# A change to a kernel

A Trainium2 kernel in Tile for eight cores. Each change is traced through the code before it is run; then its result is given, and at the end why.

## The inputs

From the reference program:

~~~python
D_MODEL = 1024
BATCH = 1
SEQ = 512
DEPTH = 2
CONV_CH = D_MODEL // 2
CONV_WIDTH = 31
DIFF_HEADS = 4
DIFF_HEAD_DIM = (D_MODEL // 2) // DIFF_HEADS // 2
DIFF_QK = 2 * DIFF_HEADS * DIFF_HEAD_DIM
DIFF_V = DIFF_HEADS * 2 * DIFF_HEAD_DIM
ROPE_THETA = 500000.0
ROT_DIM = DIFF_HEAD_DIM // 4
GDN_HEADS = 4
GDN_HEAD_DIM = (D_MODEL // 2) // GDN_HEADS
GDN_W = GDN_HEADS * GDN_HEAD_DIM
GDN_CONV = 4
GDN_CHUNK = 64
FOX_HEADS = 4
FOX_HEAD_DIM = (D_MODEL // 2) // FOX_HEADS
FOX_W = FOX_HEADS * FOX_HEAD_DIM
Q_BLOCK = 128
D_FF = ((8 * D_MODEL + 3 * 256 - 1) // (3 * 256)) * 256
EVEN_IN = 2 * CONV_CH + 2 * DIFF_QK + DIFF_V
ODD_IN = 4 * GDN_W + 2 * GDN_HEADS + 3 * FOX_W + FOX_HEADS
MIX_W = CONV_CH + DIFF_V
kernel_name = 'hybrid_conformer_diffattn_gdn_fox'
~~~

The reference program's inputs, by name, type and shape, before any split over the cores:

~~~text
x: bfloat16 [1, 512, 1024]
mix_norm_w: bfloat16 [2, 1024]
ffn_norm_w: bfloat16 [2, 1024]
final_norm_w: bfloat16 [1024]
w_in_even: bfloat16 [1, 1024, 2560]
conv_w: bfloat16 [1, 31, 512]
conv_b: bfloat16 [1, 512]
conv_ln_w: bfloat16 [1, 512]
conv_ln_b: bfloat16 [1, 512]
lambda_q1: bfloat16 [1, 64]
lambda_k1: bfloat16 [1, 64]
lambda_q2: bfloat16 [1, 64]
lambda_k2: bfloat16 [1, 64]
diff_subln_w: bfloat16 [1, 128]
gdn_conv_w: bfloat16 [1, 4, 1536]
w_in_odd: bfloat16 [1, 1024, 3596]
gdn_a_log: bfloat16 [1, 4]
gdn_dt_bias: bfloat16 [1, 4]
gdn_norm_w: bfloat16 [1, 128]
fox_forget_bias: bfloat16 [1, 4]
w_out: bfloat16 [2, 1024, 1024]
w_gate: bfloat16 [2, 1024, 2816]
w_up: bfloat16 [2, 1024, 2816]
w_down: bfloat16 [2, 2816, 1024]
~~~

## The kernel

This version passes the check below. Parts that the changes do not touch are left out, as marked.

~~~python
import numpy as np
import ml_dtypes
from concourse import mybir, bass
AF = mybir.ActivationFunctionType
OP = mybir.AluOpType
BF = mybir.dt.bfloat16
F32 = mybir.dt.float32
X = mybir.AxisListType.X
G8 = [list(range(8))]
ALL = ("core_a", "core_b", "hbm")
def input_shard_spec():
    return {
        "x": (None, ALL, None),
        "w_gate": (None, None, ALL),
        "w_up": (None, None, ALL),
        "w_down": (None, ALL, None),
    }
def _consts():
    p = np.arange(128)
    f = {}
    b = {}
    b["ident"] = np.eye(128)
    b["onesD"] = np.full((128, 128), 1 / 1024)
    b["dup"] = (p[:, None] % 64 == p[None, :] % 64) * 1.0
    b["ones512"] = np.full((128, 128), 1 / 512)
    b["ones128"] = np.full((128, 128), 1 / 128)
    b["cmask"] = np.where(p[None, :] <= p[:, None], 0.0, -1e9)
    sq = np.zeros((128, 64))
    pq = np.zeros((128, 64))
    sk = np.zeros((128, 64))
    pk = np.zeros((128, 64))
    for d in range(64):
        sq[d, d] = 1
        sk[64 + d, d] = 1
    for d in range(8):
        pq[d, d + 8] = 1
        pq[d + 8, d] = 1
        pk[64 + d, d + 8] = 1
        pk[64 + d + 8, d] = 1
    b["selq"], b["permq"], b["selk"], b["permk"] = sq, pq, sk, pk
    b["ropec"] = None
    b["ropes"] = None
    b["ones1"] = np.ones((128, 128))
    lo = p[:, None] > p[None, :]
    m8 = (lo & (p[:, None] // 8 == p[None, :] // 8)) * 1.0
    b["m8"], b["m8t"] = m8, m8.T
    for l in (8, 16, 32):
        m = ((p[:, None] // (2 * l) == p[None, :] // (2 * l)) & (p[:, None] % (2 * l) >= l) & (p[None, :] % (2 * l) < l)) * 1.0
        b["mt%d" % l] = m.T
    same = p[:, None] // 64 == p[None, :] // 64
    f["tri64"] = (same & (p[:, None] <= p[None, :])) * 1.0
    f["blk64"] = same * 1.0
    f["dmask"] = np.where(same & (p[:, None] <= p[None, :]), 0.0, -1e9)
    f["triones"] = np.concatenate([(p[:, None] <= p[None, :]) * 1.0, np.ones((128, 384))], 1)
    f["id2"] = np.eye(128)[:, :2]
    f["ind"] = np.stack([p < 64, p >= 64], 1) * 1.0
    pos = np.arange(512, dtype=np.float32)
    inv = (1.0 / (np.float32(500000.0) ** (np.arange(8, dtype=np.float32) / np.float32(8)))).astype(np.float32)
    ang = (pos[:, None] * inv[None, :]).astype(np.float32)
    C = np.ones((128, 512))
    S = np.zeros((128, 512))
    for half in (0, 64):
        for d in range(8):
            C[half + d] = C[half + 8 + d] = np.cos(ang[:, d])
            S[half + d] = np.sin(ang[:, d])
            S[half + 8 + d] = -np.sin(ang[:, d])
    C[:64] *= 0.125
    S[:64] *= 0.125
    b["ropec"], b["ropes"] = C, S
    return b, f
def kernel(tc, ins, outs):
    nc = tc.nc
    V, A, P, T, SY = nc.vector, nc.scalar, nc.gpsimd, nc.tensor, nc.sync
    out = outs[0]
    pid = nc.partition_id()
    h4 = pid % 4
    hi = pid // 4
    def cat(d, dtype, name):
        offs, o = {}, 0
        for k, v in d.items():
            offs[k] = (o, v.shape[1])
            o += v.shape[1]
        arr = np.ascontiguousarray(np.concatenate(list(d.values()), 1).astype(dtype))
        return offs, arr, o
    bd, fd = _consts()
    boff, barr, bn = cat(bd, ml_dtypes.bfloat16, "cb")
    foff, farr, fn = cat(fd, np.float32, "cf")
    cuts = [0, boff["dup"][0], boff["ropec"][0], boff["ones1"][0], bn]
    cbd = [nc.inline_tensor(np.ascontiguousarray(barr[:, a:b_]), name="cb_tab%d" % i) for i, (a, b_) in enumerate(zip(cuts, cuts[1:]))]
    cf_d = nc.inline_tensor(farr, name="cf_tab")
    fac_d = nc.inline_tensor(np.array([[1, 0], [0, -1]] * 4, np.float32), name="fac_tab")
    with tc.sbuf_pool(name="w", bufs=1) as wp, tc.sbuf_pool(name="s", bufs=1) as sp0, tc.psum_pool(name="ps", bufs=8) as pp:
        pools = [sp0]
        class _Top:
            def tile(self, *a, **k):
                return pools[-1].tile(*a, **k)
        sp = _Top()
        class scratch:
            def __init__(self, name):
                self.g = tc.sbuf_pool(name=name, bufs=1)
            def __enter__(self):
                pools.append(self.g.__enter__())
            def __exit__(self, *e):
                pools.pop()
                return self.g.__exit__(*e)
        def ps(shape=(128, 512), dt=F32):
            return pp.tile(list(shape), dt, tag="p", name="p")
        with tc.manual_schedule(engines={mybir.EngineType.Activation, mybir.EngineType.Pool}):
            xs = sp.tile([64, 1024], BF, name="xs")
            SY.dma_start(out=xs[:], in_=ins["x"][0])
            cbt = [wp.tile([128, b_ - a_], BF, name="cb%d" % i) for i, (a_, b_) in enumerate(zip(cuts, cuts[1:]))]
            A.dma_start(out=cbt[0][:], in_=cbd[0][:, :])
            stg0 = sp.tile([8, 128], BF, name="stg0")
            A.dma_start(out=stg0[:], in_=ins["mix_norm_w"][0].rearrange("(r p) -> r p", p=128))
            stg = sp.tile([96, 128], BF, name="stg")
            V.memset(stg[:], 0.0)
            wev = wp.tile([128, 8, 512], BF, tag="win", name="wev")
            wi = ins["w_in_even"][0].rearrange("(c p) n -> p c n", p=128)
            def ld(dst, base, n):
                SY.dma_start(out=dst, in_=wi[:, :, bass.ds(base, n)])
            ld(wev[:, :, 0:64], pid * 64 + 1024, 64)
            ld(wev[:, :, 64:128], pid * 64 + 1536, 64)
            ld(wev[:, :, 384:512], (pid // 2) * 128 + 2048, 128)
            ld(wev[:, :, 256:320], pid * 64 + 512, 64)
            ld(wev[:, :, 128:192], pid * 64, 64)
            SY.dma_start(out=cbt[1][:], in_=cbd[1][:, :])
            SY.dma_start(out=cbt[2][:], in_=cbd[2][:, :])
            cols = {}
            row = 0
            def vec(name, ap, n):
                nonlocal row
                SY.dma_start(out=stg[row : row + n, :], in_=ap)
                cols[name] = row
                row += n
            r8 = lambda a: a.rearrange("(r p) -> r p", p=128)
            cols.update(cw=64, cvb=80)
            for s in range(2):
                n = 16 - s
                SY.dma_start(out=stg[64 : 64 + n, 64 * s : 64 * s + 64], in_=ins["conv_w"][0, s : s + 2 * n - 1 : 2, bass.ds(pid * 64, 64)])
                SY.dma_start(out=stg[80:81, 64 * s : 64 * s + 64], in_=ins["conv_b"][:, bass.ds(pid * 64, 64)])
            SY.dma_start(out=stg[0:16, :], in_=ins["mix_norm_w"][:, :].rearrange("l (r p) -> (l r) p", p=128))
            SY.dma_start(out=stg[16:32, :], in_=ins["ffn_norm_w"][:, :].rearrange("l (r p) -> (l r) p", p=128))
            cols.update(mix0=0, mix1=8, ffn0=16, ffn1=24)
            row = 32
            vec("fin", r8(ins["final_norm_w"][:]), 8)
            vec("clnw", r8(ins["conv_ln_w"][0]), 4)
            vec("clnb", r8(ins["conv_ln_b"][0]), 4)
            vec("subln", ins["diff_subln_w"][:, :], 1)
            vec("gnorm", ins["gdn_norm_w"][:, :], 1)
            for t in range(3):
                vec("sc%d" % t, ins["gdn_conv_w"][0, :, bass.ds(h4 * 128 + 512 * t, 128)], 4)
            assert row <= 64
            lamv = sp.tile([128, 4, 64], BF, name="lamv")
            facr = sp.tile([128, 2], F32, name="facr")
            hp = sp.tile([128, 3], BF, name="hp")
            cf = wp.tile([128, fn], F32, name="cf")
            def late_loads():
                for i, k in enumerate(["lambda_q1", "lambda_k1", "lambda_q2", "lambda_k2"]):
                    SY.dma_start(out=lamv[:, i, :], in_=ins[k][0].partition_broadcast(128))
                SY.dma_start(out=facr[:], in_=fac_d[bass.ds(pid, 1), :][0].partition_broadcast(128))
                SY.dma_start(out=hp[:, 0:1], in_=ins["gdn_a_log"][0, bass.ds(h4, 1)].partition_broadcast(128))
                SY.dma_start(out=hp[:, 1:2], in_=ins["gdn_dt_bias"][0, bass.ds(h4, 1)].partition_broadcast(128))
                SY.dma_start(out=hp[:, 2:3], in_=ins["fox_forget_bias"][0, bass.ds(h4, 1)].partition_broadcast(128))
            def cB(k):
                o, n = boff[k]
                i = max(j for j in range(4) if cuts[j] <= o)
                return cbt[i][:, o - cuts[i] : o - cuts[i] + n]
            def cF(k):
                o, n = foff[k]
                return cf[:, o : o + n]
            ident = cB("ident")
            wout = [None, None]
            wg = [wp.tile([128, 8, 352], BF, name="wg%d" % l) for l in range(2)]
            wu = [wp.tile([128, 8, 352], BF, name="wu%d" % l) for l in range(2)]
            wd = [wp.tile([128, 3, 1024], BF, name="wd%d" % l) for l in range(2)]
            wsm = wp.tile([128, 8, 2], BF, name="wsm")
            DEP = mybir.DependencyInfo(mybir.DependencyClass.Sync, mybir.DependencyReason.DATA)
            wq = []
            def wload(dst, src):
                d = SY.dma_start(out=dst, in_=src)
                for prev in wq[-2:-1]:
                    tc.add_manual_dep(d.ins, prev.ins.name, DEP, reason="weight stream depth")
                if gate and gate[0] is not None:
                    tc.add_manual_dep(d.ins, gate[0].ins.name, DEP, reason="weight stream gate")
                wq.append(d)
            gate = []
            def load_out(l):
                wout[l] = wp.tile([128, 8, 1024], BF, tag="wout", name="wout%d" % l)
                src = ins["w_out"][l].rearrange("(c p) n -> p c n", p=128)
                for j in range(4):
                    wload(wout[l][:, 2 * j : 2 * j + 2, :], src[:, 2 * j : 2 * j + 2, :])
            def load_ffn(l):
                for j in range(2):
                    c = slice(4 * j, 4 * j + 4)
                    wload(wg[l][:, c, :], ins["w_gate"][l].rearrange("(c p) n -> p c n", p=128)[:, c, :])
                    wload(wu[l][:, c, :], ins["w_up"][l].rearrange("(c p) n -> p c n", p=128)[:, c, :])
                wload(wd[l][:, 0:2, :], ins["w_down"][l, 0:256, :].rearrange("(c p) n -> p c n", p=128))
                wload(wd[l][0:96, 2, :], ins["w_down"][l, 256:352, :])
            vc = wp.tile([128, 96], F32, name="vc")
            A.preload_act_table_set("natural_log_exp_and_others")
            def col(k, i=0):
                c = cols[k] + i
                return vc[:, c : c + 1]
            def colb(k, n, w):
                c = cols[k]
                return vc[:, c : c + n].unsqueeze(2).to_broadcast([128, n, w])
            vc0 = wp.tile([128, 8], F32, name="vc0")
            pst0 = ps((128, 8), BF)
            T.transpose(pst0[:], stg0[:], ident[0:8, 0:8])
            V.tensor_copy(vc0[:], pst0[:])
            ss2 = sp.tile([64, 2], F32, name="ss2")
            st_ = scratch("st")
            st_.__enter__()
            jk = sp.tile([64, 1024], BF, name="jk")
            A.activation(jk[:, 0:512], xs[:, 0:512], AF.Square, accum_out=ss2[:, 0:1])
            V.tensor_tensor(jk[:, 512:1024], xs[:, 512:1024], xs[:, 512:1024], op=OP.mult)
            V.reduce_sum(ss2[:, 1:2], jk[:, 512:1024], axis=X)
            rs0 = sp.tile([64, 1], F32, name="rs0")
            V.tensor_tensor(rs0[:], ss2[:, 0:1], ss2[:, 1:2], op=OP.add)
            A.activation(rs0[:], rs0[:], AF.Ln, bias=1e-6, scale=1.0 / 1024)
            A.activation(rs0[:], rs0[:], AF.Exp, scale=-0.5)
            xh = sp.tile([64, 1024], BF, name="xh")
            V.tensor_scalar(xh[:], xs[:], rs0[:], None, op0=OP.mult)
            h0s = []
            for j in range(2):
                pst = ps((128, 4, 64), BF)
                for c in range(4):
                    T.transpose(pst[:, c, :], xh[:, (4 * j + c) * 128 : (4 * j + c) * 128 + 128], ident[0:64, 0:64])
                hT = sp0.tile([128, 4, 64], BF, tag="hT%d" % j, bufs=2, name="h0T%d" % j)
                V.tensor_tensor(hT[:], pst[:], vc0[:, 4 * j : 4 * j + 4].unsqueeze(2).to_broadcast([128, 4, 64]), op=OP.mult)
                h0s.append(hT)
            st_.__exit__(None, None, None)
            cnt = [0]
            def nm(s):
                cnt[0] += 1
                return "%s_%d" % (s, cnt[0])
            def LE():
                A.preload_act_table_set("natural_log_exp_and_others")
            def SILU():
                A.preload_act_table_set("silu_and_others")
            def rsqrt_to(dst, src, scale, eps, post=0.0):
                A.activation(dst, src, AF.Ln, bias=eps, scale=scale)
                A.activation(dst, dst, AF.Exp, bias=post, scale=-0.5)
            def warm(n, src):
                p = ps()
                for _ in range(n):
                    T.matmul(p[:, 0:256], ident, src, start=True, stop=True)
            def norm(xT, wname, keep=0):
                xw = sp.tile([128, 8, 64], F32, tag="xw", bufs=1, name=nm("xw"))
                sq = sp.tile([128, 8, 64], BF, tag="nsq", bufs=1, name=nm("sq"))
                pss = ps((128, 64))
                for j in range(2):
                    h = slice(4 * j, 4 * j + 4)
                    A.activation(sq[:, h], xT[:, h], AF.Square)
                    for c in range(4 * j, 4 * j + 4):
                        T.matmul(pss[:], cB("onesD"), sq[:, c, :], start=c == 0, stop=c == 7)
                for j in range(2):
                    h = slice(4 * j, 4 * j + 4)
                    c0 = cols[wname] + 4 * j
                    V.tensor_tensor(xw[:, h], xT[:, h], vc[:, c0 : c0 + 4].unsqueeze(2).to_broadcast([128, 4, 64]), op=OP.mult)
                rs = sp.tile([128, 64], F32, tag="nrs", bufs=1, name=nm("rs"))
                rsqrt_to(rs[:], pss[:], 1.0, 1e-6)
                hs = []
                for j in range(2):
                    hT = sp.tile([128, 4, 64], BF, tag="hT%d" % j, bufs=2, name=nm("hT"))
                    V.tensor_tensor(hT[:], xw[:, 4 * j : 4 * j + 4, :], rs[:].unsqueeze(1).to_broadcast([128, 4, 64]), op=OP.mult)
                    hs.append(hT)
                if keep:
                    warm(keep, hs[0][:].rearrange("p c f -> p (c f)"))
                return hs
            def exchange(pairs, mode):
                with tc.collective(replica_groups=G8, shared_outs=[d for d, _ in pairs], sems=len(pairs)) as cc:
                    for (d, s), sem in zip(pairs, cc.sems):
                        inc = cc.remote_dma_broadcast_einops(d, s, remote_sem=sem, **mode)
                        cc.wait_inc(sem, inc, acquire=[d])
            def allgather_h(hs):
                H = [sp.tile([128, 8, 4, 64], BF, tag="H%d" % j, bufs=2, name=nm("H")) for j in range(2)]
                exchange([(H[j][:], hs[j][:]) for j in range(2)], dict(repeat="R p c f -> S p R c f"))
                return H
            def a2a(dst, src):
                exchange([(dst, src)], dict(rearrange="R p S f -> S p R f"))
            def hk(H, c):
                return H[c // 4][:, :, c % 4, :]
            def natural(pv, name):
                vT = sp.tile([128, 512], BF, name=name + "T")
                A.copy(vT[:], pv[:])
                pt = ps((128, 4, 128), BF)
                for t in range(4):
                    T.transpose(pt[:, t, :], vT[:, 128 * t : 128 * t + 128], ident)
                v = sp.tile([128, 4, 128], BF, name=name)
                V.tensor_copy(v[:], pt[:])
                return v
            def softmax_tile(src, width, fac_ap, pfx):
                nmx = sp.tile([128, 1], F32, tag=pfx + "nm", bufs=4, name="nm")
                V.reduce_max(nmx[:], src, axis=X, negate=True)
                pe = sp.tile([128, 512], BF, tag=pfx + "pe", bufs=3, name="pe")
                sm = sp.tile([128, 1], F32, tag=pfx + "sm", bufs=4, name="sm")
                A.activation(pe[:, 0:width], src, AF.Exp, bias=nmx[:], accum_out=sm[:])
                rc = sp.tile([128, 1], F32, tag=pfx + "rc", bufs=4, name="rc")
                V.reciprocal(rc[:], sm[:])
                if fac_ap is not None:
                    V.tensor_tensor(rc[:], rc[:], fac_ap, op=OP.mult)
                pn = sp.tile([128, 512], BF, tag=pfx + "pn", bufs=4, name="pn")
                V.tensor_scalar(pn[:, 0:width], pe[:, 0:width], rc[:], None, op0=OP.mult)
                return pn
            def pv_tile(t, pn, vs, po, dst, pfx):
                w = 128 * (t + 1)
                ppt = ps((128, 512), BF)
                for kb in range(t + 1):
                    T.transpose(ppt[:, kb * 128 : kb * 128 + 128], pn[:, kb * 128 : kb * 128 + 128], ident)
                pt = sp.tile([128, 512], BF, tag=pfx + "pt", bufs=2, name="pt")
                V.tensor_copy(pt[:, 0:w], ppt[:, 0:w])
                for kb in range(t + 1):
                    T.matmul(po[:, t * 128 : t * 128 + 128], vs[:, kb, :], pt[:, kb * 128 : kb * 128 + 128], start=kb == 0, stop=kb == t)
                A.copy(dst, po[:, t * 128 : t * 128 + 128])
            warm(16, h0s[0][:].rearrange("p c f -> p (c f)"))
            H = allgather_h(h0s)
            xT = sp.tile([128, 8, 64], F32, name="xT0")
            pst = ps((128, 8, 64), BF)
            for c in range(8):
                T.transpose(pst[:, c, :], xs[:, c * 128 : c * 128 + 128], ident[0:64, 0:64])
            V.tensor_copy(xT[:], pst[:])
            V.tensor_copy(wev[:, :, 320:384], wev[:, :, 256:320])
            V.tensor_copy(wev[:, :, 192:256], wev[:, :, 128:192])
            late_loads()
            yT = sp.tile([128, 8, 64], BF, name="yT0")
            last = [None]
            def proj(H, w, lo, n=128):
                p = ps((n, 512))
                for c in range(8):
                    last[0] = T.matmul(p[:], w[:, c, lo : lo + n], hk(H, c), start=c == 0, stop=c == 7)
                return p
            with scratch("m0"):
# ... lines 334 to 338 left out
                t1 = sp.tile([128, 512], BF, name="t1")
                t2 = sp.tile([128, 512], BF, name="t2")
                V.tensor_tensor(t1[:], pqk[:], cB("ropec"), op=OP.mult)
                V.tensor_tensor(t2[:], pqk[:], cB("ropes"), op=OP.mult)
                pgat = proj(H, wev, 256)
                lp = sp.tile([128, 2, 64], F32, name="lp")
                V.tensor_tensor(lp[:], lamv[:, 0::2, :], lamv[:, 1::2, :], op=OP.mult)
                ls = sp.tile([128, 2], F32, name="ls")
                V.reduce_sum(ls[:], lp[:], axis=X)
                le = sp.tile([128, 2], F32, name="le")
                A.activation(le[:], ls[:], AF.Exp)
                lam = sp.tile([128, 1], F32, name="lam")
                V.tensor_tensor(lam[:], le[:, 0:1], le[:, 1:2], op=OP.subtract)
                fac = sp.tile([128, 1], F32, name="fac")
                V.tensor_scalar(fac[:], lam[:], 0.2, facr[:, 1:2], op0=OP.add, op1=OP.mult)
                V.tensor_tensor(fac[:], fac[:], facr[:, 0:1], op=OP.add)
                sg = sp.tile([128, 512], F32, name="sg")
                A.activation(sg[:], pgat[:], AF.Tanh, scale=0.5)
                pval = proj(H, wev, 128)
                qk = []
                for n_, k_ in enumerate(("q", "k")):
                    pr = ps((64, 512))
                    T.matmul(pr[:], cB("sel" + k_), t1[:], start=True, stop=False)
                    T.matmul(pr[:], cB("perm" + k_), t2[:], start=False, stop=True)
                    r = sp.tile([64, 512], BF, name="rope%d" % n_)
                    A.copy(r[:], pr[:])
                    qk.append(r)
                LE()
                pst = ps((128, 96), BF)
                T.transpose(pst[:], stg[:], ident[0:96, 0:96])
                V.tensor_copy(vc[:], pst[:])
                subw = wp.tile([128, 1], F32, name="subw")
                V.tensor_scalar(subw[:], col("subln"), 0.8, None, op0=OP.mult)
                cdg = wp.tile([128, 16, 128], BF, name="cdg")
                for i in range(16):
                    V.tensor_scalar(cdg[:, i, :], cB("dup"), col("cw", i), 0.5, op0=OP.mult, op1=OP.mult)
                U = sp.tile([128, 544], BF, name="U")
                P.memset(U[:, 0:32], 0.0)
                P.memset(U[64:128, 541:544], 0.0)
                P.memset(U[0:64, 542:544], 0.0)
                V.scalar_tensor_tensor(U[0:64, 30:542], sg[0:64], 1.0, pval[0:64], op0=OP.add, op1=OP.mult)
                V.scalar_tensor_tensor(U[64:128, 29:541], sg[64:128], 1.0, pval[64:128], op0=OP.add, op1=OP.mult)
                pSs = []
                for t in range(4):
                    w = 128 * (t + 1)
                    pS = ps()
                    T.matmul(pS[:, 0:w], qk[0][:, t * 128 : t * 128 + 128], qk[1][:, 0:w], start=True, stop=False)
                    T.matmul(pS[:, w - 128 : w], ident, cB("cmask"), start=False, stop=True)
                    pSs.append(pS)
                pc = ps()
                def conv_mm(i0, i1):
                    for i in range(i0, i1):
                        T.matmul(pc[:], cdg[:, i, :], U[:, 2 * i : 2 * i + 512], start=i == 0, stop=i == 15)
                pns = [softmax_tile(pSs[t][:, 0 : 128 * (t + 1)], 128 * (t + 1), fac[:], "d") for t in range(4)]
                pts = []
                def ptrans(t):
                    w = 128 * (t + 1)
                    ppt = ps((128, 512), BF)
                    for kb in range(t + 1):
                        T.transpose(ppt[:, kb * 128 : kb * 128 + 128], pns[t][:, kb * 128 : kb * 128 + 128], ident)
                    pt = sp.tile([128, 512], BF, name="dpt%d" % t)
                    V.tensor_copy(pt[:, 0:w], ppt[:, 0:w])
                    pts.append(pt)
                conv_mm(0, 16)
                cs = sp.tile([128, 8, 64], BF, name="cs")
                A.activation(cs[:], pc[:].rearrange("p (s f) -> p s f", s=8), AF.Identity, bias=col("cvb"))
                cr = sp.tile([128, 8, 64], BF, name="cr")
                a2a(cr[:], cs[:])
                pv = proj(H, wev, 384)
                vT = sp.tile([128, 512], BF, name="vT")
                A.copy(vT[:], pv[:])
                for t in range(4):
                    ptrans(t)
                pvt = ps((128, 4, 128), BF)
                for t in range(4):
                    T.transpose(pvt[:, t, :], vT[:, 128 * t : 128 * t + 128], ident)
                vs = sp.tile([128, 4, 128], BF, name="vs")
                V.tensor_copy(vs[:], pvt[:])
                ds_ = sp.tile([128, 8, 64], BF, name="ds")
                po = ps((128, 8, 64))
                for t in range(4):
                    for kb in range(t + 1):
                        T.matmul(po[:, 2 * t : 2 * t + 2], vs[:, kb, :], pts[t][:, kb * 128 : kb * 128 + 128], start=kb == 0, stop=kb == t)
                A.copy(ds_[:, 0:4], po[:, 0:4])
                V.tensor_copy(ds_[:, 4:8], po[:, 4:8])
                dr = sp.tile([128, 8, 64], BF, name="dr")
                a2a(dr[:], ds_[:])
                warm(10, ds_[:, 0:4, :].rearrange("p c f -> p (c f)"))
                pm = ps((128, 64))
                for r in range(8):
                    T.matmul(pm[:], cB("onesD"), cr[:, r, :], start=r == 0, stop=r == 7)
                xc = sp.tile([128, 4, 64], F32, name="xc")
                for s in range(2):
                    q_ = slice(64 * s, 64 * s + 64)
                    V.tensor_tensor(xc[q_], cr[q_, s::2, :], pm[q_].unsqueeze(1).to_broadcast([64, 4, 64]), op=OP.subtract)
                sqc = sp.tile([128, 4, 64], BF, name="sqc")
                A.activation(sqc[:], xc[:], AF.Square)
                pvr = ps((128, 64))
                for r in range(4):
                    T.matmul(pvr[:], cB("ones512"), sqc[:, r, :], start=r == 0, stop=r == 3)
                rsc = sp.tile([128, 64], F32, name="rsc")
                rsqrt_to(rsc[:], pvr[:], 1.0, 1e-5)
                V.tensor_tensor(xc[:], xc[:], colb("clnw", 4, 64), op=OP.mult)
                V.tensor_tensor(xc[:], xc[:], rsc[:].unsqueeze(1).to_broadcast([128, 4, 64]), op=OP.mult)
                V.tensor_tensor(xc[:], xc[:], colb("clnb", 4, 64), op=OP.add)
                sgc = sp.tile([128, 4, 64], F32, name="sgc")
                V.tensor_scalar(sgc[:], xc[:], -1.0, 40.0, op0=OP.mult, op1=OP.min)
                A.activation(sgc[:], sgc[:], AF.Exp)
                A.activation(sgc[:], sgc[:], AF.Ln, bias=1.0)
                A.activation(sgc[:], sgc[:], AF.Exp, scale=-1.0)
                V.tensor_tensor(yT[:, 0:4, :], xc[:], sgc[:], op=OP.mult)
                yd = sp.tile([128, 4, 64], F32, name="yd")
                V.tensor_tensor(yd[:], dr[:, 0::2, :], dr[:, 1::2, :], op=OP.add)
                sqd = sp.tile([128, 4, 64], BF, name="sqd")
                A.activation(sqd[:], yd[:], AF.Square)
                pd = ps((128, 4, 64))
                T.matmul(pd[:], cB("ones128"), sqd[:], start=True, stop=True)
                rsd = sp.tile([128, 4, 64], F32, name="rsd")
                rsqrt_to(rsd[:], pd[:], 1.0, 1e-6)
                V.scalar_tensor_tensor(yT[:, 4:8, :], yd[:], subw[:], rsd[:], op0=OP.mult, op1=OP.mult)
            def out_proj(l, yT, xT):
                p = [ps((128, 4, 64)) for _ in range(2)]
                def mm(kc, j):
                    for f_ in range(4):
                        fc = 4 * j + f_
                        T.matmul(p[j][:, f_, :], wout[l][:, kc, fc * 128 : fc * 128 + 128], yT[:, kc, :],
                                 start=(kc == 0 and f_ == 0), stop=(kc == 7), skip_group_check=True)
# ... lines 466 to 468 left out
                xn = sp.tile([128, 8, 64], F32, tag="xn", bufs=2, name=nm("xn"))
                for j in range(2):
                    for kc in range(4, 8):
                        mm(kc, j)
                    V.tensor_tensor(xn[:, 4 * j : 4 * j + 4], p[j][:], xT[:, 4 * j : 4 * j + 4], op=OP.add)
                return xn
            wod_ = []
            sdg = wp.tile([128, 12, 128], BF, name="sdg")
            def build_sdg():
                for i in range(12):
                    P.tensor_scalar(sdg[:, i, :], ident, col("sc%d" % (i // 4), i % 4), None, op0=OP.mult)
            def load_odd():
                SY.dma_start(out=cbt[3][:], in_=cbd[3][:, :])
                SY.dma_start(out=cf[:], in_=cf_d[:, :])
                wod = wp.tile([128, 8, 512], BF, tag="win", name="wod")
                wio = ins["w_in_odd"][0].rearrange("(c p) n -> p c n", p=128)
                for j in range(3):
                    wload(wod[:, :, 128 * j : 128 * j + 128], wio[:, :, bass.ds(h4 * 128 + hi * 2056 + 512 * j, 128)])
                wload(wod[:, :, 384:512], wio[:, :, bass.ds(h4 * 128 + 1536, 128)])
                wload(wsm[:, :, 0:1], wio[:, :, bass.ds(h4 + hi * 1544 + 2048, 1)])
                wload(wsm[:, :, 1:2], wio[:, :, bass.ds(h4 + 2052, 1)])
                load_out(1)
                wod_.append(wod)
            def ffn(l, xT):
                H = allgather_h(norm(xT, "ffn%d" % l, 16))
# ... lines 494 to 507 left out
                for i in range(3):
                    g = sp.tile([128, 512], F32, tag="gs", bufs=2, name="g")
                    A.activation(g[0 : fw[i]], pg[i][:], AF.Silu)
                    a = sp.tile([128, 512], BF, tag="act%d" % i, bufs=2, name="a")
# ... lines 512 to 514 left out
                xn = sp.tile([128, 8, 64], F32, tag="xn", bufs=2, name=nm("xn"))
                rrs = [sp.tile([128, 8, 4, 64], BF, tag="rr%d" % j, bufs=1, name=nm("rr")) for j in range(2)]
                with tc.collective(replica_groups=G8, shared_outs=[r[:] for r in rrs], sems=2) as cc:
                    for j in range(2):
                        sd = sp.tile([128, 8, 4, 64], BF, tag="sd", bufs=2, name=nm("sd"))
# ... lines 520 to 531 left out
                for j in range(2):
                    p = ps((128, 4, 64))
                    for r in range(8):
                        T.matmul(p[:], ident, rrs[j][:, r], start=r == 0, stop=r == 7)
                    V.tensor_tensor(xn[:, 4 * j : 4 * j + 4, :], p[:], xT[:, 4 * j : 4 * j + 4, :], op=OP.add)
                return xn
            xT = out_proj(0, yT, xT)
            xT = ffn(0, xT)
            H = allgather_h(norm(xT, "mix1", 16))
            ms = sp.tile([128, 8, 64], BF, name="ms")
            load_ffn(1)
            wod = wod_[0]
            def small(H, n):
                p0 = ps((n, 512))
                for c in range(8):
                    T.matmul(p0[:], wsm[:, c, 0:n], hk(H, c), start=c == 0, stop=c == 7)
                s_ = sp.tile([n, 512], F32, name="smT%d" % n)
                V.tensor_copy(s_[:], p0[:])
                p = ps((128, 4, n))
                for t in range(4):
                    T.transpose(p[:, t, :], s_[:, 128 * t : 128 * t + 128], cF("id2")[0:n, 0:n])
                return p
            def logsig(x, n, nmx):
                mn = sp.tile([128, n], F32, name=nmx + "mn")
                ab = sp.tile([128, n], F32, name=nmx + "ab")
                V.tensor_scalar(mn[:], x, 0.0, None, op0=OP.min)
                V.scalar_tensor_tensor(ab[:], mn[:], 2.0, x, op0=OP.mult, op1=OP.subtract)
                A.activation(ab[:], ab[:], AF.Exp)
                A.activation(ab[:], ab[:], AF.Ln, bias=1.0)
                V.tensor_tensor(mn[:], mn[:], ab[:], op=OP.subtract)
                return mn
            def gdn():
                sl = lambda t: slice(128 * t, 128 * t + 128)
                psm = small(H, 2)
                x2 = sp.tile([128, 8], F32, name="x2")
                V.tensor_copy(x2[:, 0:4], psm[:, :, 0])
                V.tensor_scalar(x2[:, 4:8], psm[:, :, 1], hp[:, 1:2], -1.0, op0=OP.add, op1=OP.mult)
                l2 = logsig(x2[:], 8, "g")
                be = sp.tile([128, 4], F32, name="be")
                A.activation(be[:], l2[:, 0:4], AF.Exp)
                nbe = sp.tile([128, 4], F32, name="nbe")
                V.tensor_scalar(nbe[:], be[:], -1.0, None, op0=OP.mult)
                ea = sp.tile([128, 1], F32, name="ea")
                A.activation(ea[:], hp[:, 0:1], AF.Exp)
                g = sp.tile([128, 4], F32, name="g")
# ... lines 577 to 584 left out
                gc = sp.tile([128, 4], F32, name="gc")
                V.tensor_copy(gc[:], pgc[:])
                ngc = sp.tile([128, 4], F32, name="ngc")
                V.tensor_scalar(ngc[:], pgc[:], -1.0, None, op0=OP.mult)
                kd1 = sp.tile([128, 4], F32, name="kd1")
                V.tensor_tensor(kd1[:], pgl[:], gc[:], op=OP.subtract)
                A.activation(kd1[:], kd1[:], AF.Exp)
                kdm = sp.tile([128, 4, 2], F32, name="kdm")
                V.tensor_tensor(kdm[:], kd1[:].unsqueeze(2).to_broadcast([128, 4, 2]), cF("ind").unsqueeze(1).to_broadcast([128, 4, 2]), op=OP.mult)
                eg = sp.tile([128, 4], F32, name="eg")
                A.activation(eg[:], gc[:], AF.Exp)
                egl = sp.tile([128, 4, 2], F32, name="egl")
# ... lines 597 to 600 left out
                Gm = sp.tile([128, 4, 128], F32, name="Gm")
                V.tensor_tensor(Gm[:], pG[:], cF("dmask").unsqueeze(1).to_broadcast([128, 4, 128]), op=OP.add)
                dT = sp.tile([128, 4, 128], BF, name="dT")
                for t in range(4):
                    A.activation(dT[:, t, :], Gm[:, t, :], AF.Exp, bias=ngc[:, t : t + 1])
                egr = sp.tile([128, 512], BF, name="egr")
# ... lines 607 to 609 left out
                for j in range(3):
                    r = sp.tile([128, 515], BF, name="graw%d" % j)
# ... lines 612 to 616 left out
                for j in range(3):
# ... lines 618 to 620 left out
                    s_ = sp.tile([128, 512], BF, name="gs%d" % j)
# ... lines 622 to 624 left out
                zs = sp.tile([128, 512], BF, name="zs")
# ... lines 626 to 629 left out
                for j in range(2):
                    sq = sp.tile([128, 512], BF, name="gsq%d" % j)
# ... lines 632 to 634 left out
                    rn = sp.tile([128, 512], F32, name="grn%d" % j)
                    A.activation(rn[:], p[:], AF.Ln, bias=1e-6)
                    rb = sp.tile([128, 512], BF, name="grb%d" % j)
                    A.activation(rb[:], rn[:], AF.Exp, scale=-0.5, bias=(-0.5 * float(np.log(128.0)) if j == 0 else 0.0))
                    n_ = sp.tile([128, 512], BF, name="gn%d" % j)
# ... lines 640 to 648 left out
                bT = sp.tile([128, 4, 128], BF, name="bT")
                for t in range(4):
                    V.scalar_tensor_tensor(bT[:, t, :], pKK[:, t, :], nbe[:, t : t + 1], dT[:, t, :], op0=OP.mult, op1=OP.mult)
                qkm = sp.tile([128, 4, 128], BF, name="qkm")
                V.tensor_tensor(qkm[:], pQK[:], dT[:], op=OP.mult)
                def b4(a):
                    return a.unsqueeze(1).to_broadcast([128, 4, 128])
                n0T = sp.tile([128, 4, 128], BF, name="n0T")
                V.tensor_tensor(n0T[:], bT[:], b4(cB("m8t")), op=OP.mult)
                btl = {}
                for l in (8, 16, 32):
                    btl[l] = sp.tile([128, 4, 128], BF, name="bt%d" % l)
                    P.tensor_tensor(btl[l][:], bT[:], b4(cB("mt%d" % l)), op=OP.mult)
                def mm4(terms):
                    p = ps((128, 4, 128))
                    for t in range(4):
                        for i, (l_, r_) in enumerate(terms):
                            T.matmul(p[:, t, :], ident if l_ is None else l_[:, t, :], r_[:, t, :], start=i == 0, stop=i == len(terms) - 1)
                    return p
                ev = [0]
                def cp(p, name):
                    s_ = sp.tile([128, 4, 128], BF, name=name)
                    ev[0] += 1
                    if ev[0] % 2:
                        V.tensor_copy(s_[:], p[:])
                    else:
                        A.copy(s_[:], p[:])
                    return s_
# ... lines 677 to 680 left out
                t2_ = sp.tile([128, 4, 128], BF, name="t2m")
                V.tensor_tensor(t2_[:], n0[:], b4(ident), op=OP.add)
                t2T = sp.tile([128, 4, 128], BF, name="t2mT")
# ... lines 684 to 704 left out
                vk = sp.tile([128, 4, 2, 128], BF, name="vk")
                A.copy(vk[:, :, 0, :], ptv[:])
                V.tensor_tensor(vk[:, :, 1, :], ptk[:], eg[:].unsqueeze(2).to_broadcast([128, 4, 128]), op=OP.mult)
                kd = sp.tile([128, 4, 2, 128], BF, name="kd")
                for s in range(2):
                    V.tensor_tensor(kd[:, :, s, :], ptk[:], kdm[:, :, s : s + 1].to_broadcast([128, 4, 128]), op=OP.mult)
                uw = sp.tile([128, 4, 2, 128], BF, name="uw")
# ... lines 712 to 717 left out
                mneg = sp.tile([128, 8, 128], BF, name="mneg")
# ... lines 719 to 724 left out
                qe = sp.tile([128, 512], BF, name="qe")
                P.tensor_tensor(qe[:], qn[:], egr[:], op=OP.mult)
                pqh = mm4([(uw[:, :, 1, :], qkm)])
                qh = sp.tile([128, 512], BF, name="qh")
# ... lines 729 to 732 left out
                for n in range(8):
                    t, s = n // 2, n % 2
                    if n < 7:
# ... lines 736 to 739 left out
                        nS = sp.tile([128, 128], F32, name="S32_%d" % n)
                        nb = sp.tile([128, 128], BF, name="Sb_%d" % n)
# ... lines 742 to 753 left out
                    if s == 1:
                        sq = sp.tile([128, 128], BF, name="osq%d" % t)
# ... lines 756 to 758 left out
                        rs = sp.tile([128, 128], F32, name="ors%d" % t)
                        rsqrt_to(rs[:], pr[:], 1.0, 1e-6)
                        og = sp.tile([128, 128], F32, name="og%d" % t)
                        V.tensor_tensor(og[:], po[:, t, :], rs[:], op=OP.mult)
                        V.tensor_tensor(ms[:, 2 * t : 2 * t + 2, :].rearrange("p s f -> p (s f)"), og[:], zs[:, sl(t)], op=OP.mult)
            def fox():
# ... lines 765 to 768 left out
                q = sp.tile([128, 512], BF, name="fq")
                k = sp.tile([128, 512], BF, name="fk")
# ... lines 771 to 773 left out
                x1 = sp.tile([128, 4], F32, name="fx1")
# ... lines 775 to 780 left out
                cn = sp.tile([128, 512], F32, name="cn")
                V.tensor_copy(cn[:], pcn[:])
                po = ps()
                for t in range(4):
# ... lines 785 to 788 left out
                    ss = sp.tile([128, 512], F32, tag="fss", bufs=2, name="ss")
# ... lines 790 to 798 left out
            yT = sp.tile([128, 8, 64], BF, name="yT1")
# ... lines 800 to 802 left out
            xw = sp.tile([128, 8, 64], BF, tag="xw16", name="xwf")
            sq = sp.tile([128, 8, 64], BF, tag="nsq", bufs=1, name="sqf")
# ... lines 805 to 814 left out
            rsf = sp.tile([64, 1], F32, name="rsf")
            rsqrt_to(rsf[:], pss[:], 1.0, 1e-6)
            fr = [wp.tile([64, 8, 512], BF, tag="wout" if j == 0 else "win", name="fr%d" % j) for j in range(2)]
            fo = [sp.tile([64, 512], BF, name="fo%d" % j) for j in range(2)]
# ... lines 819 to 824 left out
~~~

## The check

Each version is built for the chip and then run in the instruction-level simulator with its race detector on. The run must end, and the outputs must be finite and agree with the reference within bounds. A version can fail by a data race, a semaphore race, a deadlock, NaN or inf, wrong values, a read of memory that it has not written, or a refusal by the build. The simulator fills memory that was never written with NaN and refuses most reads of bytes that still belong to an earlier tile. Tile gives a tile its slot at its first write; tiles of one tag take their slots in the order in which the code first writes them, while other ready work may be reordered; a deadlock over slots is found when the kernel is built. The race detector takes semaphore waits and drains, with what follows from them, as order. Queue order serves between TensorE's matmuls and transposes, except in the row-tile case below; on another engine it does not order a compute instruction's write after an earlier compute instruction's read, whatever the distance. It also counts as data races, when nothing orders them, two engines on one PSUM bank and 32-partition quadrant, reads included; two matmuls from different row tiles of one tiling mode into one bank and quadrant; and two Pool instructions in which different Q7 cores both read or both write the same 16 partitions, the cores being counted from each operand's start partition. A wait on an engine's compute instruction covers its earlier compute instructions. Most reads of SBUF or PSUM bytes last written under another tensor's name are refused, padding included.

## Change 1, to the kernel above

~~~diff
--- before.py
+++ after.py
@@ -85,7 +85,7 @@
     bd, fd = _consts()
     boff, barr, bn = cat(bd, ml_dtypes.bfloat16, "cb")
     foff, farr, fn = cat(fd, np.float32, "cf")
-    cuts = [0, boff["dup"][0], boff["ropec"][0], boff["ones1"][0], bn]
+    cuts = [0, boff["ones512"][0], boff["ropec"][0], boff["ones1"][0], bn]
     cbd = [nc.inline_tensor(np.ascontiguousarray(barr[:, a:b_]), name="cb_tab%d" % i) for i, (a, b_) in enumerate(zip(cuts, cuts[1:]))]
     cf_d = nc.inline_tensor(farr, name="cf_tab")
     fac_d = nc.inline_tensor(np.array([[1, 0], [0, -1]] * 4, np.float32), name="fac_tab")
@@ -112,8 +112,13 @@
             A.dma_start(out=cbt[0][:], in_=cbd[0][:, :])
             stg0 = sp.tile([8, 128], BF, name="stg0")
             A.dma_start(out=stg0[:], in_=ins["mix_norm_w"][0].rearrange("(r p) -> r p", p=128))
-            stg = sp.tile([96, 128], BF, name="stg")
-            V.memset(stg[:], 0.0)
+            stgc = sp.tile([17, 128], BF, name="stgc")
+            V.memset(stgc[:], 0.0)
+            for s in range(2):
+                n = 16 - s
+                A.dma_start(out=stgc[0:n, 64 * s : 64 * s + 64], in_=ins["conv_w"][0, s : s + 2 * n - 1 : 2, bass.ds(pid * 64, 64)])
+                A.dma_start(out=stgc[16:17, 64 * s : 64 * s + 64], in_=ins["conv_b"][:, bass.ds(pid * 64, 64)])
+            stg = sp.tile([62, 128], BF, name="stg")
             wev = wp.tile([128, 8, 512], BF, tag="win", name="wev")
             wi = ins["w_in_even"][0].rearrange("(c p) n -> p c n", p=128)
             def ld(dst, base, n):
@@ -125,6 +130,17 @@
             ld(wev[:, :, 128:192], pid * 64, 64)
             SY.dma_start(out=cbt[1][:], in_=cbd[1][:, :])
             SY.dma_start(out=cbt[2][:], in_=cbd[2][:, :])
+            lamv = sp.tile([128, 4, 64], BF, name="lamv")
+            facr = sp.tile([128, 2], F32, name="facr")
+            hp = sp.tile([128, 3], BF, name="hp")
+            cf = wp.tile([128, fn], F32, name="cf")
+            def late_loads():
+                for i, k in enumerate(["lambda_q1", "lambda_k1", "lambda_q2", "lambda_k2"]):
+                    SY.dma_start(out=lamv[:, i, :], in_=ins[k][0].partition_broadcast(128))
+                SY.dma_start(out=facr[:], in_=fac_d[bass.ds(pid, 1), :][0].partition_broadcast(128))
+                SY.dma_start(out=hp[:, 0:1], in_=ins["gdn_a_log"][0, bass.ds(h4, 1)].partition_broadcast(128))
+                SY.dma_start(out=hp[:, 1:2], in_=ins["gdn_dt_bias"][0, bass.ds(h4, 1)].partition_broadcast(128))
+                SY.dma_start(out=hp[:, 2:3], in_=ins["fox_forget_bias"][0, bass.ds(h4, 1)].partition_broadcast(128))
             cols = {}
             row = 0
             def vec(name, ap, n):
@@ -133,11 +149,7 @@
                 cols[name] = row
                 row += n
             r8 = lambda a: a.rearrange("(r p) -> r p", p=128)
-            cols.update(cw=64, cvb=80)
-            for s in range(2):
-                n = 16 - s
-                SY.dma_start(out=stg[64 : 64 + n, 64 * s : 64 * s + 64], in_=ins["conv_w"][0, s : s + 2 * n - 1 : 2, bass.ds(pid * 64, 64)])
-                SY.dma_start(out=stg[80:81, 64 * s : 64 * s + 64], in_=ins["conv_b"][:, bass.ds(pid * 64, 64)])
+            late_loads()
             SY.dma_start(out=stg[0:16, :], in_=ins["mix_norm_w"][:, :].rearrange("l (r p) -> (l r) p", p=128))
             SY.dma_start(out=stg[16:32, :], in_=ins["ffn_norm_w"][:, :].rearrange("l (r p) -> (l r) p", p=128))
             cols.update(mix0=0, mix1=8, ffn0=16, ffn1=24)
@@ -150,17 +162,6 @@
             for t in range(3):
                 vec("sc%d" % t, ins["gdn_conv_w"][0, :, bass.ds(h4 * 128 + 512 * t, 128)], 4)
             assert row <= 64
-            lamv = sp.tile([128, 4, 64], BF, name="lamv")
-            facr = sp.tile([128, 2], F32, name="facr")
-            hp = sp.tile([128, 3], BF, name="hp")
-            cf = wp.tile([128, fn], F32, name="cf")
-            def late_loads():
-                for i, k in enumerate(["lambda_q1", "lambda_k1", "lambda_q2", "lambda_k2"]):
-                    SY.dma_start(out=lamv[:, i, :], in_=ins[k][0].partition_broadcast(128))
-                SY.dma_start(out=facr[:], in_=fac_d[bass.ds(pid, 1), :][0].partition_broadcast(128))
-                SY.dma_start(out=hp[:, 0:1], in_=ins["gdn_a_log"][0, bass.ds(h4, 1)].partition_broadcast(128))
-                SY.dma_start(out=hp[:, 1:2], in_=ins["gdn_dt_bias"][0, bass.ds(h4, 1)].partition_broadcast(128))
-                SY.dma_start(out=hp[:, 2:3], in_=ins["fox_forget_bias"][0, bass.ds(h4, 1)].partition_broadcast(128))
             def cB(k):
                 o, n = boff[k]
                 i = max(j for j in range(4) if cuts[j] <= o)
@@ -196,7 +197,7 @@
                     wload(wu[l][:, c, :], ins["w_up"][l].rearrange("(c p) n -> p c n", p=128)[:, c, :])
                 wload(wd[l][:, 0:2, :], ins["w_down"][l, 0:256, :].rearrange("(c p) n -> p c n", p=128))
                 wload(wd[l][0:96, 2, :], ins["w_down"][l, 256:352, :])
-            vc = wp.tile([128, 96], F32, name="vc")
+            vc = wp.tile([128, 62], F32, name="vc")
             A.preload_act_table_set("natural_log_exp_and_others")
             def col(k, i=0):
                 c = cols[k] + i
@@ -208,6 +209,7 @@
             pst0 = ps((128, 8), BF)
             T.transpose(pst0[:], stg0[:], ident[0:8, 0:8])
             V.tensor_copy(vc0[:], pst0[:])
+            vcc = wp.tile([128, 17], F32, name="vcc")
             ss2 = sp.tile([64, 2], F32, name="ss2")
             st_ = scratch("st")
             st_.__enter__()
@@ -313,6 +315,12 @@
                 for kb in range(t + 1):
                     T.matmul(po[:, t * 128 : t * 128 + 128], vs[:, kb, :], pt[:, kb * 128 : kb * 128 + 128], start=kb == 0, stop=kb == t)
                 A.copy(dst, po[:, t * 128 : t * 128 + 128])
+            pst = ps((128, 17), BF)
+            T.transpose(pst[:], stgc[:], ident[0:17, 0:17])
+            V.tensor_copy(vcc[:], pst[:])
+            cdg = wp.tile([128, 16, 128], BF, name="cdg")
+            for i in range(16):
+                V.tensor_scalar(cdg[:, i, :], cB("dup"), vcc[:, i : i + 1], 0.5, op0=OP.mult, op1=OP.mult)
             warm(16, h0s[0][:].rearrange("p c f -> p (c f)"))
             H = allgather_h(h0s)
             xT = sp.tile([128, 8, 64], F32, name="xT0")
@@ -322,7 +330,6 @@
             V.tensor_copy(xT[:], pst[:])
             V.tensor_copy(wev[:, :, 320:384], wev[:, :, 256:320])
             V.tensor_copy(wev[:, :, 192:256], wev[:, :, 128:192])
-            late_loads()
             yT = sp.tile([128, 8, 64], BF, name="yT0")
             last = [None]
             def proj(H, w, lo, n=128):
@@ -341,17 +348,6 @@
                 V.tensor_tensor(t1[:], pqk[:], cB("ropec"), op=OP.mult)
                 V.tensor_tensor(t2[:], pqk[:], cB("ropes"), op=OP.mult)
                 pgat = proj(H, wev, 256)
-                lp = sp.tile([128, 2, 64], F32, name="lp")
-                V.tensor_tensor(lp[:], lamv[:, 0::2, :], lamv[:, 1::2, :], op=OP.mult)
-                ls = sp.tile([128, 2], F32, name="ls")
-                V.reduce_sum(ls[:], lp[:], axis=X)
-                le = sp.tile([128, 2], F32, name="le")
-                A.activation(le[:], ls[:], AF.Exp)
-                lam = sp.tile([128, 1], F32, name="lam")
-                V.tensor_tensor(lam[:], le[:, 0:1], le[:, 1:2], op=OP.subtract)
-                fac = sp.tile([128, 1], F32, name="fac")
-                V.tensor_scalar(fac[:], lam[:], 0.2, facr[:, 1:2], op0=OP.add, op1=OP.mult)
-                V.tensor_tensor(fac[:], fac[:], facr[:, 0:1], op=OP.add)
                 sg = sp.tile([128, 512], F32, name="sg")
                 A.activation(sg[:], pgat[:], AF.Tanh, scale=0.5)
                 pval = proj(H, wev, 128)
@@ -364,20 +360,23 @@
                     A.copy(r[:], pr[:])
                     qk.append(r)
                 LE()
-                pst = ps((128, 96), BF)
-                T.transpose(pst[:], stg[:], ident[0:96, 0:96])
-                V.tensor_copy(vc[:], pst[:])
-                subw = wp.tile([128, 1], F32, name="subw")
-                V.tensor_scalar(subw[:], col("subln"), 0.8, None, op0=OP.mult)
-                cdg = wp.tile([128, 16, 128], BF, name="cdg")
-                for i in range(16):
-                    V.tensor_scalar(cdg[:, i, :], cB("dup"), col("cw", i), 0.5, op0=OP.mult, op1=OP.mult)
                 U = sp.tile([128, 544], BF, name="U")
                 P.memset(U[:, 0:32], 0.0)
                 P.memset(U[64:128, 541:544], 0.0)
                 P.memset(U[0:64, 542:544], 0.0)
                 V.scalar_tensor_tensor(U[0:64, 30:542], sg[0:64], 1.0, pval[0:64], op0=OP.add, op1=OP.mult)
                 V.scalar_tensor_tensor(U[64:128, 29:541], sg[64:128], 1.0, pval[64:128], op0=OP.add, op1=OP.mult)
+                lp = sp.tile([128, 2, 64], F32, name="lp")
+                V.tensor_tensor(lp[:], lamv[:, 0::2, :], lamv[:, 1::2, :], op=OP.mult)
+                ls = sp.tile([128, 2], F32, name="ls")
+                V.reduce_sum(ls[:], lp[:], axis=X)
+                le = sp.tile([128, 2], F32, name="le")
+                A.activation(le[:], ls[:], AF.Exp)
+                lam = sp.tile([128, 1], F32, name="lam")
+                V.tensor_tensor(lam[:], le[:, 0:1], le[:, 1:2], op=OP.subtract)
+                fac = sp.tile([128, 1], F32, name="fac")
+                V.tensor_scalar(fac[:], lam[:], 0.2, facr[:, 1:2], op0=OP.add, op1=OP.mult)
+                V.tensor_tensor(fac[:], fac[:], facr[:, 0:1], op=OP.add)
                 pSs = []
                 for t in range(4):
                     w = 128 * (t + 1)
@@ -401,29 +400,19 @@
                     pts.append(pt)
                 conv_mm(0, 16)
                 cs = sp.tile([128, 8, 64], BF, name="cs")
-                A.activation(cs[:], pc[:].rearrange("p (s f) -> p s f", s=8), AF.Identity, bias=col("cvb"))
+                A.activation(cs[:], pc[:].rearrange("p (s f) -> p s f", s=8), AF.Identity, bias=vcc[:, 16:17])
                 cr = sp.tile([128, 8, 64], BF, name="cr")
                 a2a(cr[:], cs[:])
+                pst = ps((128, 62), BF)
+                T.transpose(pst[:], stg[:], ident[0:62, 0:62])
+                V.tensor_copy(vc[:], pst[:])
+                subw = wp.tile([128, 1], F32, name="subw")
+                V.tensor_scalar(subw[:], col("subln"), 0.8, None, op0=OP.mult)
                 pv = proj(H, wev, 384)
                 vT = sp.tile([128, 512], BF, name="vT")
                 A.copy(vT[:], pv[:])
                 for t in range(4):
                     ptrans(t)
-                pvt = ps((128, 4, 128), BF)
-                for t in range(4):
-                    T.transpose(pvt[:, t, :], vT[:, 128 * t : 128 * t + 128], ident)
-                vs = sp.tile([128, 4, 128], BF, name="vs")
-                V.tensor_copy(vs[:], pvt[:])
-                ds_ = sp.tile([128, 8, 64], BF, name="ds")
-                po = ps((128, 8, 64))
-                for t in range(4):
-                    for kb in range(t + 1):
-                        T.matmul(po[:, 2 * t : 2 * t + 2], vs[:, kb, :], pts[t][:, kb * 128 : kb * 128 + 128], start=kb == 0, stop=kb == t)
-                A.copy(ds_[:, 0:4], po[:, 0:4])
-                V.tensor_copy(ds_[:, 4:8], po[:, 4:8])
-                dr = sp.tile([128, 8, 64], BF, name="dr")
-                a2a(dr[:], ds_[:])
-                warm(10, ds_[:, 0:4, :].rearrange("p c f -> p (c f)"))
                 pm = ps((128, 64))
                 for r in range(8):
                     T.matmul(pm[:], cB("onesD"), cr[:, r, :], start=r == 0, stop=r == 7)
@@ -436,6 +425,20 @@
                 pvr = ps((128, 64))
                 for r in range(4):
                     T.matmul(pvr[:], cB("ones512"), sqc[:, r, :], start=r == 0, stop=r == 3)
+                pvt = ps((128, 4, 128), BF)
+                for t in range(4):
+                    T.transpose(pvt[:, t, :], vT[:, 128 * t : 128 * t + 128], ident)
+                vs = sp.tile([128, 4, 128], BF, name="vs")
+                V.tensor_copy(vs[:], pvt[:])
+                ds_ = sp.tile([128, 8, 64], BF, name="ds")
+                po = ps((128, 8, 64))
+                for t in range(4):
+                    for kb in range(t + 1):
+                        T.matmul(po[:, 2 * t : 2 * t + 2], vs[:, kb, :], pts[t][:, kb * 128 : kb * 128 + 128], start=kb == 0, stop=kb == t)
+                A.copy(ds_[:, 0:4], po[:, 0:4])
+                V.tensor_copy(ds_[:, 4:8], po[:, 4:8])
+                dr = sp.tile([128, 8, 64], BF, name="dr")
+                a2a(dr[:], ds_[:])
                 rsc = sp.tile([128, 64], F32, name="rsc")
                 rsqrt_to(rsc[:], pvr[:], 1.0, 1e-5)
                 V.tensor_tensor(xc[:], xc[:], colb("clnw", 4, 64), op=OP.mult)
~~~

### Trace

1. The hunks in order.
 - `cuts[1]` moves from `dup` to `ones512`: `cbt[0]` and `cbt[1]` change width.
 - New `stgc` [17,128] BF, a V memset, four DMAs on the A queue with `pid`; `stg` shrinks to [62,128] and loses its memset.
 - `lamv`, `facr`, `hp`, `cf`, `late_loads` move up; `late_loads()` now runs before the `stg` loads; the `cw`/`cvb` columns and their SY loads go.
 - `vc` becomes [128,62]; new `vcc` [128,17] F32 in `wp`.
 - Before the first `warm(16,...)`: a transpose of `stgc` into PSUM tag `p`, a copy to `vcc`, and the `cdg` build.
 - The `lp`..`fac` chain moves behind `U`; the `vc` transpose and `subw` move behind `a2a(cr[:], cs[:])`; the conv bias reads `vcc[:, 16:17]`.
 - `pvt`..`a2a(dr[:], ds_[:])` moves behind `pvr`; `warm(10,...)` is dropped.

2. Constant tables. The dictionary order gives `ident` 0, `onesD` 128, `dup` 256, `ones512` 384, and `ropec` later (its key is set to None before `ones1`, so its place holds). `cuts` begins 0, 384. `cB("dup")` has o=256, picks j=0 and yields `cbt[0][:, 256:384]`. `cB("ones512")` has o=384, picks j=1 and yields columns 0:128 of `cbt[1]`. `cbt[0]` is loaded whole by `A.dma_start(out=cbt[0][:], in_=cbd[0][:, :])` with the same cuts. `dup` is thus written before the earlier `cdg` build reads it, in the tile that is named.

3. Is every byte of `stgc` written? The memset covers all 17 rows. For s=0, n=16: rows 0..15, columns 0:64, source slice 0:31:2, 16 taps. For s=1, n=15: rows 0..14, columns 64:128, source 1:30:2, 15 taps. Row 15, columns 64:128, keeps zero, as the 31-tap filter needs. Row 16 gets `conv_b` in both halves. Memset and DMAs overlap, so Tile orders the DMAs behind it; the DMAs are mutually disjoint. The memset has no predecessor, so the A queue, although in manual order, waits only briefly. Partition starts 0 and 16 are DMA destinations, not engine operands. Closed.

4. Can the A queue use `pid`? In the printed code the plain DMAs with `pid` were on SY. The value comes from `nc.partition_id()` and is used as an expression, `bass.ds(pid * 64, 64)`; expressions are lowered to register operations on the engine that uses them. The Trainium skill puts plain DMAs from ACT on HWDGE like those from SP. Nothing printed ties `pid` to SY. A small residual doubt stays.

5. Does `stg`, without its memset, have unwritten rows? Rows: 0:16 mix, 16:32 ffn, then `row = 32`: fin to 40, clnw to 44, clnb to 48, subln 48, gnorm 49, row 50; three `sc` loads of 4 reach 62. The widths are 128: `r8` uses p=128, subln is 2·64, gnorm is 512/4, `sc` takes a ds of 128. All 62 rows are written, and `T.transpose(pst[:], stg[:], ident[0:62, 0:62])` reads exactly those. `vc` has 62 columns, all copied; the highest printed index is `sc2`+3 = 61.

6. The new transpose writes 17 bf16 columns, an odd count. The Trainium skill's PSUM page says that a 2-byte transpose writes in pairs and pairs a last lone slot with zero, zeroing the half-word after it. Which bytes are those? The tile starts its own bank; elements 0..16 take bytes 0..33 and the zero falls in bytes 34..35, within the padding of the same bank. No live tile shares the bank, and `V.tensor_copy(vcc[:], pst[:])` reads only 17 elements. Step is one and the start is 4-byte aligned, so each element lands at its own address. Output and input are both BF; the identity slice is [17,17] from partition 0. Whether the builder objects to an odd count is not stated; no rule printed does.

7. The `cdg` loop. i=0 reads `vcc[:, 0:1]`, i=8 reads 8:9, i=15 reads 15:16: F32 scalars from SBUF, written by the copy just before. The taps at row i are (2i, 2i+1) in the two halves of the partitions, because transposing puts columns 0:64 of `stgc` on partitions 0:64. This equals the old `vc` columns 64..79. The bias column 16 equals old column 80. `cdg` is in `wp`, written under its own name before `conv_mm(0, 16)` reads it. The V read after the V write of `vcc` is ordered by Tile's tracked dependency.

8. `vc` is now written late. Does anything read it first? `h0s` uses `vc0`. Within `m0` the printed readers are `subw`, `colb("clnw",...)`, `colb("clnb",...)`, all after the new copy. `build_sdg` is defined after `m0` closes, so its call, not printed, comes later. `norm` calls come later too. Lines 334 to 338 are left out; they stand where the old `vc` was also not yet written, so they could not have read it. No printed line still uses `col("cw"...)` or `col("cvb")`.

9. `late_loads()` earlier: `lamv`, `facr` and `hp` tiles stand above the function and the call; `sp` is `sp0` then, as at the old call (scratch `st` had been exited). `lp` reads `lamv` and `fac` reads `facr` later. The `fac` chain ends before `softmax_tile(..., fac[:], "d")`. `le`'s Exp now follows `LE()`, whose set includes exp; the Tanh before it is unaffected.

10. PSUM slots, 8 under tag `p`. The new 17-column tile comes after `pst0` and two `h0T` tiles, each with its V reader ahead in code; live count at most 4, then `warm`. In `m0`: `pSs` 4 plus `pc` is 5; the moved `pst` (62) makes it 6 at most by then, read at once by the V copy. Later `pm`, `pvr`, `pvt`, `po`: `pvr` stays live over `pvt` and `po`, three tiles. At that point the four `ppt` have V copies in code before. In code order 8 is never exceeded, so code order itself is a feasible schedule.

11. Manual order on Activation: vT copy, sqc Square, ds_ copy, rsc Ln/Exp. Square needs `xc`, hence `pm`, hence `cr` from all peers. Could a peer hold back `cr` until `dr` arrives? `a2a(cr[:], cs[:])` comes before everything that reads `cr`, and its source `cs` depends on `pc` and `vcc` only. `a2a(dr[:], ds_[:])` needs `po`, not a peer's `dr`. All eight cores run the same order, so there is no cycle. `dr` is first read by `yd`, after its a2a; each exchange waits on its own `cc.sems` entry with `acquire=[d]`.

12. Removed waits: `warm(10,...)` wrote a PSUM tile no one reads and read `ds_`; nothing consumed it. `V.tensor_copy(ds_[:, 4:8]...)` and `A.copy(ds_[:, 0:4]...)` share the bank of `po`; Tile serializes two engines within a tensor's bank, and the pair is only moved. The transposes with 17 and 62 rows both start at row 0, in banks of their own, so no second row tile meets them there.

13. Space: `stgc` adds 256 bytes, `vcc` 68, `vc` loses 136, the constant tables sum to the same; `cdg` is in the persistent pool before and after. Growth is a few hundred bytes.

14. Weighing: no fault follows from the printed lines. The riskiest new access is the odd 17-column transpose, closed by the bank-sized tile and the read limited to `pst[:]`; next is `pid` on the A queue, closed by its being an expression. The forecast is a pass, with those two builder questions as the remaining doubt.

Verdict before the run: it passes the check (chance of passing: 82 in 100).

### Result

The version passed the check.

## Why change 1 passed

A near version produced NaN or inf:

~~~text
concourse.bass_interp.WorkerFailure: Worker process crashed during simulation: 1 (exit code 1), 2 (exit code 1), 3 (exit code 1), 4 (exit code 1), 5 (exit code 1), 6 (exit code 1), 7 (exit code 1), 8 (exit code 1)
Worker 1 raised bass_rust.NonfiniteError: p_413 has 256 nan elements, 3.125%
(The other workers' errors are in this exception's `raised`, and on stderr.)
~~~

From that version to this one:

~~~diff
--- before.py
+++ after.py
@@ -119,5 +119,5 @@
                 A.dma_start(out=stgc[0:n, 64 * s : 64 * s + 64], in_=ins["conv_w"][0, s : s + 2 * n - 1 : 2, bass.ds(pid * 64, 64)])
                 A.dma_start(out=stgc[16:17, 64 * s : 64 * s + 64], in_=ins["conv_b"][:, bass.ds(pid * 64, 64)])
-            stg = sp.tile([64, 128], BF, name="stg")
+            stg = sp.tile([62, 128], BF, name="stg")
             wev = wp.tile([128, 8, 512], BF, tag="win", name="wev")
             wi = ins["w_in_even"][0].rearrange("(c p) n -> p c n", p=128)
@@ -198,5 +198,5 @@
                 wload(wd[l][:, 0:2, :], ins["w_down"][l, 0:256, :].rearrange("(c p) n -> p c n", p=128))
                 wload(wd[l][0:96, 2, :], ins["w_down"][l, 256:352, :])
-            vc = wp.tile([128, 64], F32, name="vc")
+            vc = wp.tile([128, 62], F32, name="vc")
             A.preload_act_table_set("natural_log_exp_and_others")
             def col(k, i=0):
@@ -404,6 +404,6 @@
                 cr = sp.tile([128, 8, 64], BF, name="cr")
                 a2a(cr[:], cs[:])
-                pst = ps((128, 64), BF)
-                T.transpose(pst[:], stg[:], ident[0:64, 0:64])
+                pst = ps((128, 62), BF)
+                T.transpose(pst[:], stg[:], ident[0:62, 0:62])
                 V.tensor_copy(vc[:], pst[:])
                 subw = wp.tile([128, 1], F32, name="subw")
~~~

The easiest break was `stg`, which lost `V.memset(stg[:], 0.0)` in this change. Its rows are now filled by DMAs alone: 16 + 16 + 8 + 4 + 4 + 1 + 1 + 3·4 = 62. The line that keeps it right is `stg = sp.tile([62, 128], BF, name="stg")`, together with `T.transpose(pst[:], stg[:], ident[0:62, 0:62])`: every row read has been loaded.

The near version had 64 rows in the tile and in the transpose, so rows 62 and 63 were never written. The deciding rule is the check's: memory never written holds NaN. Transposed, two rows become two columns on 128 partitions, 256 elements; 256 of 128·64 = 8192 is 3.125%, exactly what the message says of `p_413`. The message names only that tile, but the count fits `pst` of the late transpose, and the lines that differ touch only `stg`, `vc` and that transpose, so it is that tile.

Before the change the tile had 96 rows and the memset gave the unloaded ones zeros. `stgc` keeps its own memset, which covers row 15, columns 64:128. In the near version columns 62 and 63 of `vc` have no printed reader (the last index is 61), so on a chip stale bytes there would probably be harmless; not run.

The trace in hindsight. The forecast was right. Step 5 decided it: it counted 62 loaded rows against `ident[0:62, 0:62]`, the very gap that the near version had. Step 14 ranked the odd transpose above this access.
Step 11 is false in "each exchange waits on its own `cc.sems` entry": `cc.wait_inc` here only declares a count; the call itself holds nothing, and later reads and writes of the buffer in `acquire=[d]` wait. Its finding of no cycle stands.
Step 4's claim about `pid` on the A queue and step 6's on builder limits for 17 columns were doubts left on builder behaviour; the pass settles both for build and simulator. Step 8 reasoned about left-out lines from their position.

To carry over. When a change removes the memset of a staging tile, add up the rows that the DMAs write and compare the sum with the rows that the transpose reads, not with a rounded tile height.
